# A change to a kernel

A Trainium2 kernel in raw Bass. Each change is traced through the code before it is run; then its result is given, and at the end why.

## The inputs

From the reference program:

~~~python
D_MODEL = 2048
BATCH = 1
SEQ = 256
DEPTH = 2
CHUNK = 64
N_A_LAYERS = DEPTH // 2
N_B_LAYERS = DEPTH - N_A_LAYERS
D_FF = 4 * D_MODEL
SSM_EXPAND = 2
D_INNER = SSM_EXPAND * D_MODEL
SSM_HEAD_DIM = 64
SSM_HEADS = D_INNER // SSM_HEAD_DIM
SSM_GROUPS = 8
SSM_STATE = 128
SSM_CONV = 4
CONV_DIM = D_INNER + 2 * SSM_GROUPS * SSM_STATE
IN_PROJ_DIM = 2 * D_INNER + 2 * SSM_GROUPS * SSM_STATE + SSM_HEADS
DIFF_HEAD_DIM = 128
DIFF_HEADS = D_MODEL // (2 * DIFF_HEAD_DIM)
DIFF_V_DIM = 2 * DIFF_HEAD_DIM
Q_BLOCK = 128
EPS = 1e-5
kernel_name = "yoco_mamba2_diff_attn_trunk"
_drawn_inputs = setup_inputs
def setup_inputs(seed: int = 0) -> dict:
    key = jax.random.key(seed)
    ks = jax.random.split(key, 26)
    f32 = jnp.float32
    def nrm(k, shape, scale):
        return jax.random.normal(k, shape, f32) * scale
    def gain(k, shape):
        return 1.0 + 0.02 * jax.random.normal(k, shape, f32)
    u = jax.random.uniform(ks[8], (N_A_LAYERS, SSM_HEADS), f32)
    dt0 = jnp.maximum(jnp.exp(u * (math.log(0.1) - math.log(0.001)) + math.log(0.001)), 1e-4)
    dt_bias = dt0 + jnp.log(-jnp.expm1(-dt0))
    a_log = jnp.log(jax.random.uniform(ks[9], (N_A_LAYERS, SSM_HEADS), f32, 1.0, 16.0))
    return {
        "x": jax.random.normal(ks[0], (BATCH, SEQ, D_MODEL), f32),
        "mlp_norm_w": gain(ks[1], (DEPTH, D_MODEL)),
        "w_up": nrm(ks[2], (DEPTH, D_MODEL, D_FF), D_MODEL ** -0.5),
        "w_down": nrm(ks[3], (DEPTH, D_FF, D_MODEL), D_FF ** -0.5),
        "ssm_norm_w": gain(ks[4], (N_A_LAYERS, D_MODEL)),
        "ssm_w_in": nrm(ks[5], (N_A_LAYERS, D_MODEL, IN_PROJ_DIM), D_MODEL ** -0.5),
        "ssm_conv_w": nrm(ks[6], (N_A_LAYERS, SSM_CONV, CONV_DIM), SSM_CONV ** -0.5),
        "ssm_conv_b": nrm(ks[7], (N_A_LAYERS, CONV_DIM), 0.02),
        "ssm_dt_bias": dt_bias,
        "ssm_a_log": a_log,
        "ssm_d": gain(ks[10], (N_A_LAYERS, SSM_HEADS)),
        "ssm_out_norm_w": gain(ks[11], (N_A_LAYERS, D_INNER)),
        "ssm_w_out": nrm(ks[12], (N_A_LAYERS, D_INNER, D_MODEL), D_INNER ** -0.5),
        "kv_norm_w": gain(ks[13], (D_MODEL,)),
        "w_kv": nrm(ks[14], (D_MODEL, 2 * D_MODEL), D_MODEL ** -0.5),
        "k_norm_w": gain(ks[15], (DIFF_HEAD_DIM,)),
        "attn_norm_w": gain(ks[16], (N_B_LAYERS, D_MODEL)),
        "w_q": nrm(ks[17], (N_B_LAYERS, D_MODEL, D_MODEL), D_MODEL ** -0.5),
        "q_norm_w": gain(ks[18], (N_B_LAYERS, DIFF_HEAD_DIM)),
        "lam_q1": nrm(ks[19], (N_B_LAYERS, DIFF_HEAD_DIM), 0.1),
        "lam_k1": nrm(ks[20], (N_B_LAYERS, DIFF_HEAD_DIM), 0.1),
        "lam_q2": nrm(ks[21], (N_B_LAYERS, DIFF_HEAD_DIM), 0.1),
        "lam_k2": nrm(ks[22], (N_B_LAYERS, DIFF_HEAD_DIM), 0.1),
        "subln_w": gain(ks[23], (N_B_LAYERS, DIFF_V_DIM)),
        "w_o": nrm(ks[24], (N_B_LAYERS, D_MODEL, D_MODEL), D_MODEL ** -0.5),
    }
def setup_inputs(seed=0):
    import zlib
    import numpy as np
    out = dict(_drawn_inputs(seed))
    spreads = {}
    factors = {'mlp_norm_w': 2.732,
     'ssm_d': 4.763,
     'ssm_out_norm_w': 3.509,
     'kv_norm_w': 6.789,
     'k_norm_w': 8.0,
     'attn_norm_w': 8.0,
     'q_norm_w': 8.0,
     'lam_k1': 2.73,
     'subln_w': 7.95}
    for name, (base, spread) in spreads.items():
        noise = np.random.default_rng([zlib.crc32(name.encode()), seed]).standard_normal(out[name].shape)
        drawn = base * np.exp(spread * noise) if base else spread * noise
        out[name] = __import__('jax').numpy.asarray(drawn.astype(out[name].dtype))
    for name, factor in factors.items():
        out[name] = (out[name] * factor).astype(out[name].dtype)
    return out
~~~

## The kernel

This version passes the check below. Parts that the changes do not touch are left out, as marked.

~~~python
import math
import numpy as np
import concourse.bass as bass
import concourse.mybir as mybir
from contextlib import ExitStack
F32 = mybir.dt.float32
F32R = mybir.dt.float32r
ALU = mybir.AluOpType
ACT = mybir.ActivationFunctionType
AX = mybir.AxisListType
P = 128
SEQ, D, FF = 256, 2048, 8192
TT = SEQ // P
KT = D // P
NB = 512
INNER, HEADS, HP, GROUPS = 4096, 64, 64, 8
HG = HEADS // GROUPS
GC = INNER // GROUPS
CH = 64
TAPS = 4
CT = (INNER + 2 * GROUPS * P) // P
# ... lines 22 to 66 left out
    first = FRESH_UNITS if c == 0 else UP_UNITS
# ... lines 68 to 88 left out
C_CONV, C_CBIAS, C_NORM = 0, TAPS * CT, (TAPS + 1) * CT
# ... lines 90 to 107 left out
class Chain:
    def __init__(self, eng, sem):
        self.eng, self.sem, self.n, self.base = eng, sem, 0, 0
# ... lines 111 to 114 left out
    def count(self, ins):
        ins.then_inc(self.sem, 1)
        self.n += 1
        return self.n
    def after(self, n):
        self.eng.wait_ge(self.sem, self.base + n)
    def enter(self, i, first, per):
        self.before = self.n
# ... lines 123 to 140 left out
def trunk(nc, x, mlp_norm_w, w_up, w_down, ssm_norm_w, ssm_w_in, ssm_conv_w, ssm_conv_b, ssm_dt_bias,
# ... lines 142 to 144 left out
    with ctx:
        def sb(name, shape, dt=F32):
            return ctx.enter_context(nc.sbuf_tensor(name, shape, dt))
        sems = {}
        def sem(name):
            if name not in sems:
                sems[name] = ctx.enter_context(nc.semaphore(name))
            return sems[name]
# ... lines 153 to 164 left out
        colv = sb("colv", [P, 6, HEADS])
# ... lines 166 to 185 left out
        xraw = view(1024).rearrange("p (t c) -> p t c", t=TT)
        bcx = view(512).rearrange("p (i t) -> p i t", i=2)
        bct = view(512).rearrange("p (i t) -> p i t", i=2)
        cvx = view(1024).rearrange("p (i t) -> p i t", i=4)
        th = view(512).rearrange("p (i t) -> p i t", i=2)
# ... lines 191 to 196 stand in the diff
        cb = view(384)
        lamv = view(4 * P, 0).rearrange("p (n c) -> p n c", n=4)
# ... lines 199 to 230 left out
        channels = (qT.rearrange("p s t -> p (s t)"), s1.rearrange("p s k -> p (s k)"))
        acc = [ctx.enter_context(nc.psum_tensor(f"acc{i}", [P, TT, NB], F32)) for i in range(2)]
# ... lines 233 to 238 stand in the diff
        halves = (acc[0], acc[1])
        form_bank = {"P1": aux[0][:, 0, :], "P5": aux[0][:, 1, :], "P6": aux[1][:, 0, :], "P7": aux[1][:, 1, :],
                     "P2": acc[0][:, 0, :], "P4": acc[0][:, 1, :], "P3": acc[1][:, 0, :]}
# ... lines 242 to 244 left out
        wo_banks = (acc[0], acc[1], aux[1], aux[0])
        out_banks = (acc[0], acc[1], aux[0], aux[1])
        rows_dram = nc.dram_tensor("decay_rows", [HEADS, SEQ], F32).ap()
        conv_w = lambda j, ct: col(par, ct + (C_CONV + j * CT))
        conv_b = lambda ct: col(par, ct + C_CBIAS)
        param = lambda c: col(par, c)
        def to_channels(bank):
            return lambda i, t: bank[:, i // 2, (i % 2) * SEQ + t * P:(i % 2) * SEQ + (t + 1) * P]
        def turned_tile(bank, i):
            return bank[:, i // 2, (i % 2) * SEQ:(i % 2 + 1) * SEQ]
# ... lines 255 to 257 left out
        def squares(ap):
            return ap.rearrange("p (b i) -> p b i", i=32)
        x_banks = (acc[1], aux[0], aux[1], acc[0])
        block = ctx.enter_context(nc.Block())
        @block.sync
        def _(sp):
            x_v = x[0].rearrange("(t p) c -> p t c", p=P)
            def load(pos, off, parts):
                wait(sp, sem("lo_made"), pos.done(off) - RING)
                dst = raw[:, pos.raw_slot(off), :].rearrange("p (c k n) -> p c k n", c=len(parts), k=parts[0].shape[1])
                for c, src in enumerate(parts):
                    sp.dma_start(dst[:, c], src).then_inc(sem(f"raw_in{pos.raw_slot(off)}"), 32 // len(parts))
# ... lines 270 to 287 left out
            def group(g, first=False):
                pos = Pos(IN0, g, PER_GROUP)
                for j in range(4):
                    if first and j == 3:
                        param_rows()
                    load(pos, j, [w_in[:, 4 * j:4 * j + 4, one(g * P + (2 * INNER + i * GROUPS * P), P)] for i in range(2)])
                blocks(pos, 4, w_in, g * GC + INNER, 8)
                blocks(pos, 12, w_in, g * GC, 8)
# ... lines 296 to 301 left out
            def mlp(layer, base, load0):
# ... lines 303 to 309 left out
                def direct_load(n, src):
                    sp.wait_ge(sem("lo_made"), direct[n] + 1)
                    slot = (load0 + n) % RING
                    sp.dma_start(raw[:, slot, :].rearrange("p (k n) -> p k n", k=2), src).then_inc(sem(f"raw_in{slot}"), 32)
# ... lines 314 to 359 left out
        def _(pe):
# ... lines 361 to 371 left out
            def piece(pos, off, ps, ncol, kt, first, last):
                pe.wait_ge(sem("lo_made"), pos.done(off))
# ... lines 374 to 401 left out
            def transposes(dst, src, tiles=4):
                for i in range(tiles):
                    for t in range(TT):
                        tr = pe.transpose(dst(i, t), src(i, t), ident[:, :])
                return tr
            pe.wait_ge(sem("ident_made"), 2)
            pe.wait_ge(sem("norm_in"), 16)
            pe.transpose(acc[0][:, 0, 0:KT], prow[0:KT, 3, :], ident[0:KT, 0:KT]).then_inc(sem("norm_turned"), 1)
            def turn_x(i):
# ... lines 411 to 413 left out
                transposes(to_channels(x_banks[i]), lambda c, t: h[:, t, (4 * i + c) * P:(4 * i + c + 1) * P]).then_inc(sem("x_turned"), 1)
            def dt_product(i):
                pe.wait_ge(sem("lo_made"), 1)
                pe.wait_ge(sem("x_split"), i + 1)
                o = acc[1][0:HEADS, 0, 0:SEQ]
# ... lines 419 to 427 left out
            for i in range(20):
                pe.transpose(acc[1][:, 1, 0:P], ident[:, :], ident[:, :])
# ... lines 430 to 432 left out
            def turn_dt_and_params():
                pe.wait_ge(sem("dtT_made"), 1)
                for t in range(TT):
                    tr = pe.transpose(acc[1][:, 1, t * HEADS:(t + 1) * HEADS], dtT[0:HEADS, t * P:(t + 1) * P], ident[0:HEADS, 0:HEADS])
# ... lines 437 to 439 left out
                c = 0
                for r, n in enumerate(ROWS):
# ... lines 442 to 452 stand in the diff
                        xk = xtok[:, 2 * (k % 2):2 * (k % 2) + 2, t, k // 2, :]
                        for q in range(2):
                            mm = pe.matmul(aux[1][q * CH:(q + 1) * CH, t, c].rearrange("p (j c) -> p j c", j=2),
                                           m0[:, k, t * P + q * CH:t * P + (q + 1) * CH], xk, start=True, stop=True)
                mm.then_inc(sem("y_ready"), 1)
            def decays():
# ... lines 459 to 461 left out
                    pe.matmul(aux[1][0:HEADS, 0, t * P:(t + 1) * P], da[:, t, :], kmat[:, 4, :], start=True, stop=True)
                o = lambda n: aux[1][:, 1, n * HEADS:(n + 1) * HEADS]
# ... lines 464 to 482 stand in the diff
                        piece(pos, j, acc[0], NB, RA + 2 * (j - 4), j == 4, j == 11)
                    else:
                        piece(pos, j, acc[1], NB, RA + 2 * (j - 12), j == 12, j == 19)
                    if j == 1 and first:
                        turn_dt_and_params()
                    if j == 3 and first:
                        rs_over_partitions()
                    if j == 6 and first:
# ... lines 491 to 512 stand in the diff
                    pe.wait_ge(sem("gate_lo"), GROUPS - 2)
                    pe.wait_ge(sem("x_read"), GROUPS)
# ... lines 515 to 526 stand in the diff
                for k in range(2):
                    for t in range(TT):
# ... lines 529 to 597 left out
            def turn_q(r):
                pe.wait_ge(sem("q_normed"), r + 1)
                transposes(to_channels(aux[1]), lambda i, t: kq[:, t, i * P:(i + 1) * P]).then_inc(sem("q_turned"), 1)
# ... lines 601 to 630 left out
            def turn_o(r):
                pe.wait_ge(sem("o_normed"), r + 1)
                transposes(to_channels(aux[0]), lambda i, t: ob[:, t, i * P:(i + 1) * P]).then_inc(sem("o_turned"), 1)
# ... lines 634 to 696 left out
        def _(act_e):
# ... lines 698 to 703 left out
            def hi(pos, off):
                a.wait_ge(sem(f"raw_in{pos.raw_slot(off)}"), pos.turn(off) * 32)
                wait(a, sem("w_used"), pos.done(off) - RING)
                a.activation(whi[:, pos.slot(off), :], raw[:, pos.raw_slot(off), :], ACT.Copy).then_inc(sem("hi_made"), 1)
# ... lines 708 to 713 left out
            a.activation(par[:, N_SSM:N_SSM + KT], acc[0][:, 0, 0:KT], ACT.Copy).then_inc(sem("norm_made"), 1)
# ... lines 715 to 724 left out
            def start(j):
                if j == 0:
                    x_squares(0)
                if j == 1:
                    x_squares(1)
                    a.wait_ge(sem("w_used"), 1)
                    a.activation(dtT[0:HEADS, :], acc[1][0:HEADS, 0, 0:SEQ], ACT.Copy).then_inc(sem("dtT_made"), 1)
# ... lines 732 to 734 left out
                if j == 3:
                    a.wait_ge(sem("dt_abs"), 1)
                    a.activation(dts[:, 2, :], dts[:, 1, :], ACT.Exp, scale=-1.0).then_inc(sem("dt_exp"), 1)
                if j == 4:
                    a.wait_ge(sem("par_turned"), 1)
                    a.activation(par[:, 0:C_NORM], aux[1][:, 0, 0:C_NORM], ACT.Copy, scale=0.5)
                    a.activation(par[:, N_MLP0:N_SUB], aux[1][:, 0, N_MLP0:N_SUB], ACT.Copy).then_inc(sem("par_made"), 1)
                    a.activation(par[:, N_SUB:], aux[1][:, 0, N_SUB:PARAMS], ACT.Copy, scale=1.0 - LAMBDA_INIT).then_inc(sem("par_made"), 1)
# ... lines 743 to 748 left out
                if j == 8:
                    a.wait_ge(sem("decays_ready"), 1)
                    a.activation(rowsb[0:HEADS, :], aux[1][0:HEADS, 0, 0:SEQ], ACT.Copy).then_inc(sem("rows_made"), 1)
                    a.activation(colv[:, 0:4, :].rearrange("p n h -> p (n h)"), aux[1][:, 1, 0:4 * HEADS], ACT.Copy)
                    a.activation(colv[:, 4:6, :].rearrange("p n h -> p (n h)"), aux[1][:, 1, 4 * HEADS:6 * HEADS], ACT.Exp).then_inc(sem("decays_read"), 1)
            def gate_hi(r):
                a.wait_ge(sem("g_channels"), r * 64 + 64)
                for i in range(4):
# ... lines 757 to 778 stand in the diff
                    ins.then_inc(sem("g_normed"), 1)
            def read_x_product(dst, ps, n):
                for t in range(TT):
                    ins = a.activation(dst[:, t, :], ps[:, t, 0:n], ACT.Copy, scale=x_rs[:, t:t + 1])
                return ins
            def group(g, first, second=False):
                pos = Pos(IN0, g, PER_GROUP)
                for j in range(PER_GROUP):
# ... lines 787 to 793 stand in the diff
                        for i in range(2):
                            ct = g + (INNER // P + i * GROUPS)
                            ins = a.activation(bct[:, i, :], bcx[:, i, :], ACT.Identity,
                                               bias=conv_b(ct), scale=conv_w(3, ct))
                        ins.then_inc(sem("bc_tap"), 1)
                    if j == 10:
# ... lines 800 to 802 left out
                        a.activation(th, bct, ACT.Tanh).then_inc(sem("bc_tanh"), 1)
                    if not first:
                        tail(j, g - 1)
                    if j == 14:
                        a.wait_ge(sem("cb_ready"), g + 1)
                        if not first:
                            a.wait_ge(sem("y_ready"), g)
                        a.activation(cb, aux[0][:, 1, 0:3 * P], ACT.Copy).then_inc(sem("cb_read"), 1)
                    if j == 15:
                        if first:
                            a.wait_ge(sem("x_rstd"), 1)
# ... lines 814 to 831 stand in the diff
            group(1, False, True)
            with a.Fori(2, GROUPS) as g:
                group(g, False)
# ... lines 835 to 842 left out
            def resid_hi(n, turned, targets, signal="turned_hi"):
                a.wait_ge(sem("spread"), turned * 64)
                for region, w in targets:
                    for i in range(4):
                        ins = a.activation(squares(st[:, region + 4 * n + i, 0, :]), channel_tiles[turned % 2][:, i], ACT.Copy, scale=param(w + 4 * n + i))
                ins.then_inc(sem(signal), 1)
# ... lines 849 to 855 stand in the diff
                if i == 24:
                    gate_hi(GROUPS - 1)
# ... lines 858 to 862 left out
            def mlp(layer, base, load0, R, T, T_carry, before, after):
# ... lines 864 to 871 left out
                def form_hi(unit, form, made):
                    i = form_buffer[form]
                    if form in ("P1", "P2", "P3"):
                        a.wait_ge(sem(f"quad_in{i}"), 32 * (made + 1))
                    else:
                        a.wait_ge(sem("t_made"), 4 * made + {"P5": 1, "P7": 2, "P6": 3, "P4": 4}[form])
                    a.wait_ge(sem("w_used"), unit + 1 - RING)
                    a.activation(whi[:, unit % RING, :], quad[:, i, :], ACT.Copy).then_inc(sem("hi_made"), 1)
                def first_form(unit, made, free, n):
# ... lines 881 to 892 left out
                def sums_hi(n, made, src):
                    a.wait_ge(sem("sums_made"), 5 * layer + made)
                    a.activation(st[:, SX + n:SX + n + 4, 0, :], src.rearrange("p t c -> p (t c)").rearrange("p (f x) -> p f x", f=4),
                                 ACT.Copy).then_inc(sem("sums_hi"), 1)
                for c in range(4):
                    for p, (at, units) in enumerate(chunk_pairs(c)):
                        start = base + chunk_start(c) + at
                        made = 15 * layer + formed(c, p)
# ... lines 901 to 947 left out
            def read_q(r):
                a.wait_ge(sem("w_used"), Pos(ATT0, r, PER_PAIR).done(23))
                a.wait_ge(sem("k_turned"), r + 1)
                read_scaled(lambda t: kq[:, t, :], acc[1]).then_inc(sem("q_read"), 1)
            def make_qT(r):
                a.wait_ge(sem("q_turned"), r + 1)
                a.activation(qT, whole(aux[1]), ACT.Copy, scale=param(N_Q)).then_inc(sem("qT_made"), 1)
# ... lines 955 to 985 left out
            def pair(j, first):
                pos = Pos(ATT0, j, PER_PAIR)
                for i in range(PER_PAIR):
# ... lines 989 to 1022 left out
                    if i == (20 if first else 19):
# ... lines 1024 to 1026 left out
                        read_scaled(lambda t: kq[:, t, :], acc[0]).then_inc(sem("k_read"), 1)
# ... lines 1028 to 1054 left out
        def _(v):
            link = Chain(v, sem("v_chain"))
            def lo(pos, off):
                v.wait_ge(sem("hi_made"), pos.done(off))
                s = pos.slot(off)
                v.tensor_tensor(wlo[:, s, :], raw[:, pos.raw_slot(off), :], whi[:, s, :].bitcast(F32), ALU.subtract).then_inc(sem("lo_made"), 1)
# ... lines 1061 to 1072 left out
            def lambda_sums():
                v.wait_ge(sem("lam_in"), 4 * 16)
                for i in range(2):
                    last = v.tensor_tensor(lamt[:, i, :], lamv[:, 2 * i, :], lamv[:, 2 * i + 1, :], ALU.mult)
                link(last)
                v.tensor_reduce(lam_s, lamt, AX.X, ALU.add).then_inc(sem("lam_summed"), 1)
# ... lines 1079 to 1084 left out
            def start(j):
# ... lines 1086 to 1089 left out
                if j == 2:
# ... lines 1091 to 1101 left out
                    ins.then_inc(sem("dt_read"), 1)
                    v.wait_ge(sem("dt_read"), 1)
# ... lines 1104 to 1116 left out
                if j == 6:
                    for n in (7, 5, 3):
                        link(v.scalar_tensor_tensor(tm(7), tm(7), 1.0 / n, tm(6), ALU.add, ALU.mult))
                if j == 7:
                    link(v.scalar_tensor_tensor(tm(7), tm(7), 1.0, tm(5), ALU.add, ALU.mult))
                    link(v.tensor_scalar(tm(1), tm(0), 0.0, None, ALU.max))
                    link(v.scalar_tensor_tensor(dt[:, :, :].rearrange("p t h -> p (t h)"), tm(7), 2.0, tm(1), ALU.mult, ALU.add))
# ... lines 1124 to 1128 left out
                if j == 10:
                    v.wait_ge(sem("decays_read"), 1)
                    link(v.tensor_tensor(colv[:, 4, :], colv[:, 4, :], dt[:, 0, :], ALU.mult))
# ... lines 1132 to 1135 left out
            def conv(pairs):
                made, last = [0, 0], [None, None]
                for sh in range(1, TAPS):
                    for i, (dst, src, ct) in enumerate(pairs):
                        if sh > 1:
                            link.after(made[i])
                        last[i] = v.scalar_tensor_tensor(dst[:, sh:], src[:, 0:SEQ - sh], conv_w(TAPS - 1 - sh, ct), dst[:, sh:], ALU.mult, ALU.add)
                        if sh < TAPS - 1:
                            made[i] = link.count(last[i])
# ... lines 1145 to 1152 stand in the diff
                every = cols(table, r * HG, HG).rearrange("p (k a) -> p a k", a=2)[:, half]
                return every.unsqueeze(2).unsqueeze(3).to_broadcast([P, 4, 2, 32])
# ... lines 1155 to 1158 left out
            heads = lambda ap: ap.rearrange("p (h c) -> p h c", h=HG)
            def gate_lo(r):
                v.wait_ge(sem("gate_hi"), r + 1)
                for i in range(4):
                    kt = r * 4 + (RB + i)
                    ins = v.scalar_tensor_tensor(squares(one_tile(st, kt, 1)), g_tiles[:, i], param(r * 4 + (N_OUT + i)),
# ... lines 1165 to 1189 stand in the diff
                        for half in range(2):
                            v.tensor_tensor(in_order(gbuf[:, t, :], half), heads_tok(t, half), half_heads(dskip[:, :], r, half), ALU.mult)
                    for half in range(2):
                        ins = v.tensor_tensor(in_order(xe, half), heads_tok(0, half), half_heads(colv[:, 4, :], r, half), ALU.mult)
                    ins.then_inc(sem("x_skip"), 1)
                    v.wait_ge(sem("x_skip"), r + 1)
                    for t in range(TT):
# ... lines 1197 to 1218 stand in the diff
            def group(g, first, second=False):
# ... lines 1220 to 1227 stand in the diff
                        v.wait_ge(sem("w_used"), pos.done(3))
                        if first:
                            v.wait_ge(sem("rs_row_made"), 1)
                        v.tensor_tensor(bcx, aux[0][:, :, 0:SEQ], rs_row[:, :].unsqueeze(1).to_broadcast([P, 2, SEQ]), ALU.mult).then_inc(sem("bc_read"), 1)
                    if j == 9:
# ... lines 1233 to 1239 stand in the diff
                        v.tensor_tensor(rows, rows, from_token, ALU.add).then_inc(sem("exponents"), 1)
# ... lines 1241 to 1252 stand in the diff
                group(g, False)
                link.leave(GROUPS - 2)
            def add_resid(n, pos, last, scaled, ps):
                v.wait_ge(sem("w_used"), pos.done(last))
                hb = h[:, :, n * NB:(n + 1) * NB]
                if not scaled:
                    v.tensor_tensor(hb, ps[:, :, :], hb, ALU.add).then_inc(sem("resid_added"), 1)
                    return
                for t in range(TT):
                    ins = v.scalar_tensor_tensor(hb[:, t], ps[:, t, :], h_rs[:, t:t + 1], hb[:, t], ALU.mult, ALU.add)
                ins.then_inc(sem("resid_added"), 1)
            def turn(src, n, parity):
                wait(v, sem("spread_out"), (n - 2) * 16)
                v.transpose(squares_t[parity].rearrange("p (t q k i) -> p t k q i", q=4, k=4, t=TT),
                            src.rearrange("p t (k q i) -> p t k q i", k=4, q=4)).then_inc(sem("turned"), 1)
# ... lines 1268 to 1270 left out
            def resid_lo(n, turned, targets, ready=None, signal="turned_lo"):
                v.wait_ge(sem(ready[0] if ready else "turned_hi"), ready[1] if ready else turned)
                for region, w in targets:
                    for i in range(4):
                        kt = region + 4 * n + i
                        ins = v.scalar_tensor_tensor(squares(st[:, kt, 1, :]), channel_tiles[turned % 2][:, i], param(w + 4 * n + i),
                                                     squares(st[:, kt, 0, :].bitcast(F32)), ALU.mult, ALU.subtract)
                ins.then_inc(sem(signal), 1)
            def resid_ms(squared):
                v.wait_ge(sem("h_squared"), squared)
                link(v.tensor_reduce(h_ms, h_ss.rearrange("p (t n) -> p t n", t=TT), AX.X, ALU.add))
                return mean_eps(h_ms, h_ms, D, EPS)
# ... lines 1283 to 1289 stand in the diff
                if i == 24:
                    gate_lo(GROUPS - 1)
# ... lines 1292 to 1297 left out
            def add_half(layer, n, unit):
                half = n % 2
                v.wait_ge(sem("w_used"), unit + 1)
                v.tensor_tensor(sums[half], halves[half][:, :, :], sums[half], ALU.add).then_inc(sem("half_read"), 1)
            def add_down(layer, c, n, R, unit):
# ... lines 1303 to 1305 left out
                for t in range(TT):
                    ins = v.scalar_tensor_tensor(hb[:, t], sums[n % 2][:, t, :], h_rs[:, t:t + 1], hb[:, t], ALU.mult, ALU.add)
                ins.then_inc(sem("resid_added"), 1)
            def mlp(layer, base, load0, R, T, T_carry, before, after, prev, squared):
# ... lines 1310 to 1321 left out
                def t1_t3(made):
                    v.wait_ge(sem("quad_in1"), 32 * (made + 1))
                    v.tensor_tensor(quad[:, 0, :], quad[:, 1, :], quad[:, 0, :], ALU.subtract).then_inc(sem("t_made"), 1)
                    v.wait_ge(sem("quad_in3"), 32 * (made + 1))
                    v.tensor_tensor(quad[:, 1, :], quad[:, 3, :], quad[:, 1, :], ALU.subtract).then_inc(sem("t_made"), 1)
                def t2(made):
                    v.wait_ge(sem("t_made"), 4 * made + 1)
                    v.tensor_tensor(quad[:, 0, :], quad[:, 3, :], quad[:, 0, :], ALU.subtract).then_inc(sem("t_made"), 1)
                def t4(made):
                    v.wait_ge(sem("t_made"), 4 * made + 3)
                    v.tensor_tensor(quad[:, 2, :], quad[:, 2, :], quad[:, 0, :], ALU.subtract).then_inc(sem("t_made"), 1)
                def add_forms(unit, made):
                    v.wait_ge(sem("form_copied"), made + 1)
# ... lines 1335 to 1339 left out
                    v.tensor_tensor(c22, form_bank["P5"], u3, ALU.add).then_inc(sem("forms_read"), 1)
                    v.wait_ge(sem("forms_read"), made + 1)
                def token_sums(dst, a11, a12, a21, a22):
                    f = dst.rearrange("p t c -> p (t c)").rearrange("p (f x) -> p f x", f=4)
                    s1, s2, s3, s4 = (f[:, i].rearrange("p (k b i) -> p k b i", k=2, i=32) for i in range(4))
                    made = link.count(v.tensor_tensor(s1, a21, a22, ALU.add))
# ... lines 1346 to 1359 left out
                def sums_lo(n, made, src):
                    v.wait_ge(sem("sums_hi"), 5 * layer + made)
# ... lines 1362 to 1378 left out
                for c in range(4):
                    for p, (at, units) in enumerate(chunk_pairs(c)):
                        start = base + chunk_start(c) + at
                        made = 15 * layer + formed(c, p)
# ... lines 1383 to 1468 left out
            def normalise(count, signal):
                v.wait_ge(sem("kq_rstd"), count)
# ... lines 1471 to 1583 left out
            for t in range(TT):
                v.wait_ge(sem("last_ready"), t + 1)
                last = h[:, t, 3 * NB:]
                v.scalar_tensor_tensor(last, halves[1][:, t, :], h_rs[:, t:t + 1], last, ALU.mult, ALU.add).then_inc(sem("last_added"), 1)
        @block.gpsimd
        def _(gp):
# ... lines 1590 to 1632 left out
            def rows_of(g):
                src = rows_dram[one(g * HG, HG), :]
                gp.dma_start(m0, src.unsqueeze(0).to_broadcast([P, HG, SEQ])).then_inc(sem("row_in"), 16)
# ... lines 1636 to 1638 left out
            def mask_cb(g):
                gp.wait_ge(sem("cb_read"), g + 1)
                keep(cb.rearrange("p (n l) -> p n l", l=P)[:, 0:3:2, :], [[0, TT], [1, P]], 0, -1, 0.0, "cb_masked")
# ... lines 1642 to 1644 left out
            def x_back(r):
                gp.wait_ge(sem("x_out"), r * 16 + 16)
# ... lines 1647 to 1652 stand in the diff
            def g_back(r):
                gp.wait_ge(sem("g_out"), r * 16 + 16)
                for q in range(4):
                    gp.dma_start(zg[32 * q:32 * q + 32].rearrange("c t f -> c (t f)").rearrange("c (b f) -> c b f", f=P),
                                 gate_dram[:, :, :, q, :].rearrange("t b c f -> c (t b) f")).then_inc(sem("g_channels"), 16)
# ... lines 1658 to 1670 stand in the diff
            x_back(GROUPS - 1)
            gate_rstd(GROUPS - 1)
            g_out(GROUPS - 1)
            g_back(GROUPS - 1)
# ... lines 1675 to 1695 left out
            def kq_rstd(count):
                gp.wait_ge(sem("kq_ms"), count)
# ... lines 1698 to 1736 left out
~~~

## The check

Each version is built for the chip and then run in the instruction-level simulator with its race detector on. The run must end, and the outputs must be finite and agree with the reference within bounds. A version can fail by a data race, a semaphore race, a deadlock, NaN or inf, wrong values, a read of memory that it has not written, or a refusal by the build. The simulator fills memory that was never written with NaN and refuses most reads of bytes that still belong to an earlier tile.

## Change 1, to the kernel above

~~~diff
--- before.py
+++ after.py
@@ -191,6 +191,7 @@
         gbuf = view(1024).rearrange("p (t c) -> p t c", t=TT)
         xdt = view(1024).rearrange("p (t c) -> p t c", t=TT)
         xtok = xdt.rearrange("p t c -> p (t c)").rearrange("p (q t k c) -> p q t k c", q=4, t=TT, k=4)
+        x_raw_tiles = xraw.rearrange("p t c -> p (t c)").rearrange("p (b k i) -> p k b i", k=4, i=32)
         g_tiles = zg.rearrange("p t c -> p (t c)").rearrange("p (b k i) -> p k b i", k=4, i=32)
         m0 = view(2048).rearrange("p (h l) -> p h l", h=HG)
         xe, off = view(512), view(512)
@@ -233,6 +234,7 @@
         aux = [ctx.enter_context(nc.psum_tensor(f"aux{i}", [P, TT, NB], F32)) for i in range(2)]
         spread_dram = nc.dram_tensor("spread", [2, TT, 4, 32, 4, P], F32).ap()
         gate_dram = nc.dram_tensor("gate", [TT, 4, 32, 4, P], F32).ap()
+        x_raw_dram = nc.dram_tensor("x_raw", [TT, 4, 32, 4, P], F32).ap()
         back_dram = nc.dram_tensor("back", [4, 32, 4, 2 * P], F32).ap()
         keys_dram = nc.dram_tensor("keys", [TT, 4, 32, 4, P], F32).ap()
         banks = acc + aux
@@ -442,11 +444,16 @@
                     tr = pe.transpose(aux[1][:, 0, c:c + n], prow[0:n, r, :], ident[0:n, 0:n])
                     c += n
                 tr.then_inc(sem("par_turned"), 1)
-            def scan(r):
+            def scan(r, bc):
                 pe.wait_ge(sem("xdt_made"), r + 1)
                 pe.wait_ge(sem("m_made"), r + 1)
                 pe.wait_ge(sem("z_read"), r + 1)
-                pe.matmul(acc[1][:, 0, :], cb[:, P:2 * P], xe, start=True, stop=True)
+                pe.wait_ge(sem("bc_read"), bc)
+                if isinstance(r, int) and r == 0:
+                    pe.wait_ge(sem("decays_read"), 1)
+                else:
+                    pe.wait_ge(sem("y_read"), r)
+                pe.matmul(aux[0][:, 0, :], cb[:, P:2 * P], xe, start=True, stop=True)
                 for k in range(HG):
                     c = slice(k * HP, (k + 1) * HP)
                     for t in range(TT):
@@ -464,19 +471,17 @@
                 for n, k, t in ((0, 0, 0), (1, 1, 0), (2, 0, 1), (3, 1, 1), (4, 2, 0), (5, 3, 1)):
                     mm = pe.matmul(o(n), kmat[:, k, :], da[:, t, :], start=True, stop=True)
                 mm.then_inc(sem("decays_ready"), 1)
-            def group(g, first):
+            def group(g, first, second=False):
                 pos = Pos(IN0, g, PER_GROUP)
                 for j in range(PER_GROUP):
-                    if j == 0:
-                        if not first:
-                            pe.wait_ge(sem("cb_read"), g)
+                    if j == 0 and not first:
+                        pe.wait_ge(sem("cb_read"), g)
+                        if not second:
+                            pe.wait_ge(sem("off_scaled"), g - 1)
                     if j == 4 and not first:
                         pe.wait_ge(sem("x_read"), g)
-                    if j == 12:
-                        if first:
-                            pe.wait_ge(sem("dt_read"), 1)
-                        else:
-                            pe.wait_ge(sem("off_scaled"), g)
+                    if j == 12 and first:
+                        pe.wait_ge(sem("dt_read"), 1)
                     if j < 4:
                         bc_piece(pos, j)
                     elif j < 12:
@@ -491,22 +496,16 @@
                         pe.wait_ge(sem("par_made"), 2)
                         pe.wait_ge(sem("rs_row_made"), 1)
                         decays()
-                    if j == 8 and not first:
-                        scan(g - 1)
+                    if j == 10 and not first:
+                        scan(g - 1, g + 1)
                     if j == 10:
                         pe.wait_ge(sem("bc_conv"), g + 1)
                         b, c = bct[:, 0, :], bct[:, 1, :]
                         pe.matmul(aux[0][:, 1, 0:SEQ], b[:, 0:P], c, start=True, stop=True)
                         pe.matmul(aux[0][:, 1, SEQ:SEQ + P], b[:, P:], c[:, P:], start=True, stop=True).then_inc(sem("cb_ready"), 1)
-                    if j == 14:
-                        pe.wait_ge(sem("x_read"), g + 1)
-                        if first:
-                            pe.wait_ge(sem("decays_read"), 1)
-                        else:
-                            pe.wait_ge(sem("y_read"), g)
-                        transposes(to_channels(aux[1]), lambda i, t: xraw[:, t, i * P:(i + 1) * P]).then_inc(sem("x_raw_turned"), 1)
             group(0, True)
-            with pe.Fori(1, GROUPS) as g:
+            group(1, False, True)
+            with pe.Fori(2, GROUPS) as g:
                 group(g, False)
             for i, (n, kt) in enumerate(OUT_ORDER):
                 if i == 0:
@@ -515,12 +514,13 @@
                 if n == 0 and kt in (24, 28):
                     pe.wait_ge(sem("gate_lo"), GROUPS - 1 if kt == 24 else GROUPS)
                 if n == 1 and kt == 0:
-                    pe.wait_ge(sem("y_read"), GROUPS)
+                    pe.wait_ge(sem("z_read"), GROUPS)
                 if n == 2 and kt == 0:
                     pe.wait_ge(sem("cb_read"), GROUPS)
+                    pe.wait_ge(sem("y_read"), GROUPS)
                 piece(Pos(OUT0), i, out_banks[n], NB, RB + kt, kt == 0, kt == 30)
-                if i == 9:
-                    scan(GROUPS - 1)
+                if i == 11:
+                    scan(GROUPS - 1, GROUPS)
             def direct_piece(unit, ps, kt, starts, last):
                 pe.wait_ge(sem("lo_made"), unit + 1)
                 hi, lo = (v[:, unit % RING, :].rearrange("p (k n) -> p k n", k=2) for v in (whi, wlo))
@@ -757,22 +757,32 @@
                     ins = a.activation(squares(one_tile(st, r * 4 + (RB + i), 0)), g_tiles[:, i], ACT.Copy, scale=param(r * 4 + (N_OUT + i)))
                 ins.then_inc(sem("gate_hi"), 1)
             def tail(j, r):
-                if j == 1:
+                if j == 0:
+                    a.wait_ge(sem("x_raw_turned"), r * 64 + 64)
+                    for i in range(4):
+                        ct = r * 4 + i
+                        a.activation(squares(cvx[:, i, :]), x_raw_tiles[:, i], ACT.Identity,
+                                     bias=conv_b(ct), scale=conv_w(3, ct)).then_inc(sem("x_tap"), 1)
+                if j == 2:
+                    a.wait_ge(sem("x_conv_lin"), r * 4 + 2)
+                    a.wait_ge(sem("bc_conv"), r + 1)
+                    a.activation(th, cvx[:, 0:2, :], ACT.Tanh).then_inc(sem("x_tanh"), 1)
+                if j == 3:
                     a.wait_ge(sem("x_conv_lin"), r * 4 + 4)
                     a.wait_ge(sem("x_conv"), r * 2 + 1)
                     a.activation(th, cvx[:, 2:4, :], ACT.Tanh).then_inc(sem("x_tanh"), 1)
-                if j == 5:
+                if j == 6:
                     a.wait_ge(sem("w_used"), Pos(IN0, r, PER_GROUP).done(19))
                     wait(a, sem("gate_lo"), r)
                     for t in range(TT):
                         ins = a.activation(zg[:, t, :], acc[1][:, t, :], ACT.Tanh, scale=x_rh[:, t:t + 1])
                     ins.then_inc(sem("z_tanh"), 1)
-                if j == 15:
+                if j == 16:
                     a.wait_ge(sem("gated"), r + 1)
                     for t in range(TT):
                         ins = a.activation(zg[:, t, :], gbuf[:, t, :], ACT.Square, accum_out=g_ss[:, t:t + 1])
                     ins.then_inc(sem("g_squared"), 1)
-                if j == 17:
+                if j == 18:
                     a.wait_ge(sem("g_rstd"), r + 1)
                     for t in range(TT):
                         ins = a.activation(gbuf[:, t, :], gbuf[:, t, :], ACT.Copy, scale=g_rs[:, t:t + 1])
@@ -787,7 +797,7 @@
                     hi(pos, j)
                     if first:
                         start(j)
-                    if j == 4 and not first and not second:
+                    if j == 5 and not first and not second:
                         gate_hi(g - 2)
                     if j == 8:
                         a.wait_ge(sem("bc_read"), g + 1)
@@ -814,18 +824,9 @@
                         a.wait_ge(sem("w_used"), pos.done(11))
                         read_x_product(xraw, acc[0], NB).then_inc(sem("x_read"), 1)
                     if j == 18:
-                        a.wait_ge(sem("x_raw_turned"), g + 1)
-                        for i in range(4):
-                            ct = g * 4 + i
-                            a.activation(cvx[:, i, :], turned_tile(aux[1], i), ACT.Identity,
-                                         bias=conv_b(ct), scale=conv_w(3, ct)).then_inc(sem("x_tap"), 1)
-                    if j == 17:
                         a.wait_ge(sem("exponents"), g + 1)
                         a.activation(m0, m0, ACT.Relu, scale=-1.0).then_inc(sem("clamped"), 1)
                     if j == 19:
-                        a.wait_ge(sem("x_conv_lin"), g * 4 + 2)
-                        a.wait_ge(sem("bc_conv"), g + 1)
-                        a.activation(th, cvx[:, 0:2, :], ACT.Tanh).then_inc(sem("x_tanh"), 1)
                         a.wait_ge(sem("clamped"), g + 1)
                         a.activation(m0, m0, ACT.Exp, scale=-1.0).then_inc(sem("decay_made"), 1)
             group(0, True)
@@ -849,7 +850,7 @@
             to_mlp0, to_att, to_mlp1 = [(RA, N_MLP0)], [(RA, N_KV), (RC, N_ATT)], [(RA, N_MLP1)]
             for i in range(len(OUT_ORDER)):
                 hi(Pos(OUT0), i)
-                if i == 4:
+                if i == 5:
                     gate_hi(GROUPS - 2)
                 if i != 8:
                     tail(i if i < 8 else i - 1, GROUPS - 1)
@@ -1145,8 +1146,19 @@
                 return last
             def conv_x(r, i0):
                 v.wait_ge(sem("x_tap"), r * 4 + (i0 + 2))
-                for ins in conv([(cvx[:, i, :], turned_tile(aux[1], i), r * 4 + i) for i in (i0, i0 + 1)]):
-                    ins.then_inc(sem("x_conv_lin"), 1)
+                made = {}
+                for sh in range(1, TAPS):
+                    for edge in (0, 1):
+                        for i in (i0, i0 + 1):
+                            dst, src, w = squares(cvx[:, i, :]), x_raw_tiles[:, i], conv_w(TAPS - 1 - sh, r * 4 + i)
+                            dst, src = (dst[:, 1:, 0:sh], src[:, :7, 32 - sh:]) if edge else (dst[:, :, sh:], src[:, :, 0:32 - sh])
+                            if sh > 1:
+                                link.after(made[edge, i])
+                            ins = v.scalar_tensor_tensor(dst, src, w, dst, ALU.mult, ALU.add)
+                            if sh < TAPS - 1:
+                                made[edge, i] = link.count(ins)
+                            elif edge:
+                                ins.then_inc(sem("x_conv_lin"), 1)
             def by_head(table, r):
                 return cols(table, r * HG, HG).unsqueeze(2).to_broadcast([P, HG, HP])
             def half_heads(table, r, half):
@@ -1165,25 +1177,27 @@
                                                  squares(one_tile(st, kt, 0).bitcast(F32)), ALU.mult, ALU.subtract)
                 ins.then_inc(sem("gate_lo"), 1)
             def tail(j, r):
-                if j == 0:
+                if j in (0, 1):
+                    conv_x(r, 2 * j)
+                if j == 2:
                     v.wait_ge(sem("x_tanh"), r * 2 + 1)
                     v.scalar_tensor_tensor(cvx[:, 0:2, :], th, 1.0, cvx[:, 0:2, :], ALU.add, ALU.mult).then_inc(sem("x_conv"), 1)
-                if j == 1:
+                if j == 3:
                     v.wait_ge(sem("decay_made"), r + 1)
                     v.wait_ge(sem("cb_masked"), r + 1)
                     both = m0.rearrange("p h (t l) -> p h t l", t=TT)
                     within = cb.rearrange("p (n l) -> p n l", l=P)[:, 0:3:2, :]
                     v.tensor_tensor(both, both, within.unsqueeze(1).to_broadcast([P, HG, TT, P]), ALU.mult).then_inc(sem("m_made"), 1)
-                if j == 2:
+                if j == 4:
                     v.wait_ge(sem("x_tanh"), r * 2 + 2)
                     v.scalar_tensor_tensor(cvx[:, 2:4, :], th, 1.0, cvx[:, 2:4, :], ALU.add, ALU.mult).then_inc(sem("x_conv"), 1)
                     v.wait_ge(sem("x_conv"), r * 2 + 2)
                     v.transpose(gbuf.rearrange("p t c -> p (t c)").rearrange("p (b t k i) -> p k t b i", b=4, t=TT, k=4),
                                 cvx.rearrange("p k (t b i) -> p k t b i", t=TT, b=4)).then_inc(sem("x_squares"), 1)
-                if j == 6:
+                if j == 7:
                     v.wait_ge(sem("z_tanh"), r + 1)
                     v.scalar_tensor_tensor(zg, zg, 1.0, acc[1][:, :, :], ALU.add, ALU.mult).then_inc(sem("z_read"), 1)
-                if j == 8:
+                if j == 10:
                     v.wait_ge(sem("x_tokens"), r * 64 + 64)
                     v.wait_ge(sem("dskip_in"), 16)
                     for t in range(TT):
@@ -1197,22 +1211,22 @@
                         for half in range(2):
                             ins = v.tensor_tensor(heads_tok(t, half), heads_tok(t, half), half_heads(dt[:, t, :], r, half), ALU.mult)
                     ins.then_inc(sem("xdt_made"), 1)
-                if j == 13:
+                if j == 14:
                     v.wait_ge(sem("y_ready"), r + 1)
                     v.tensor_tensor(heads(off), heads(acc[1][:, 0, :]), by_head(colv[:, 5, :], r), ALU.mult).then_inc(sem("off_scaled"), 1)
                     v.tensor_tensor(gbuf, aux[1][:, :, :], gbuf, ALU.add).then_inc(sem("y_summed"), 1)
                     v.wait_ge(sem("off_scaled"), r + 1)
                     v.wait_ge(sem("y_summed"), r + 1)
                     v.tensor_tensor(gbuf[:, 1, :], gbuf[:, 1, :], off, ALU.add).then_inc(sem("y_read"), 1)
-                if j == 14:
+                if j == 15:
                     v.wait_ge(sem("y_read"), r + 1)
                     for t in range(TT):
                         ins = v.scalar_tensor_tensor(gbuf[:, t, :], gbuf[:, t, :], x_rs[:, t:t + 1], zg[:, t, :], ALU.mult, ALU.mult)
                     ins.then_inc(sem("gated"), 1)
-                if j == 16:
+                if j == 17:
                     v.wait_ge(sem("g_squared"), r + 1)
                     mean_eps(g_ms, g_ss, GC, 4 * EPS).then_inc(sem("g_ms"), 1)
-                if j == 17:
+                if j == 18:
                     v.wait_ge(sem("g_normed"), r + 1)
                     v.transpose(xdt.rearrange("p t c -> p (t c)").rearrange("p (t q k i) -> p t k q i", t=TT, q=4, k=4),
                                 gbuf.rearrange("p t (k q i) -> p t k q i", k=4, q=4)).then_inc(sem("g_turned"), 1)
@@ -1220,8 +1234,12 @@
                 pos = Pos(IN0, g, PER_GROUP)
                 for j in range(PER_GROUP):
                     lo(pos, j)
-                    if j == 4 and not first and not second:
+                    if j == 5 and not first and not second:
                         gate_lo(g - 2)
+                    if j == 15:
+                        v.wait_ge(sem("x_read"), g + 1)
+                        v.transpose(cvx.rearrange("p i l -> p (i l)").rearrange("p (t q k i) -> p t k q i", t=TT, q=4, k=4),
+                                    xraw.rearrange("p t (k q i) -> p t k q i", k=4, q=4)).then_inc(sem("raw_squares"), 1)
                     if not first:
                         tail(j, g - 1)
                     if j == 7:
@@ -1233,7 +1251,7 @@
                         v.wait_ge(sem("bc_tap"), g + 1)
                         conv([(bct[:, i, :], bcx[:, i, :], g + (INNER // P + i * GROUPS))
                               for i in range(2)])[1].then_inc(sem("bc_conv_lin"), 1)
-                    if j == 16:
+                    if j == 17:
                         v.wait_ge(sem("row_in"), g * 16 + 16)
                         from_token = cols3(colv, 0, 4, g * HG).rearrange("p c h -> p h c").unsqueeze(3).to_broadcast([P, HG, 4, CH])
                         rows = m0.rearrange("p h (c l) -> p h c l", c=4)
@@ -1241,12 +1259,10 @@
                     if j == 10:
                         v.wait_ge(sem("bc_tanh"), g + 1)
                         v.scalar_tensor_tensor(bct, th, 1.0, bct, ALU.add, ALU.mult).then_inc(sem("bc_conv"), 1)
-                    if j in (18, 19):
-                        conv_x(g, 2 * (j - 18))
                     if first:
                         start(j)
             group(0, True)
-            GROUP_LINKS = 12
+            GROUP_LINKS = 20
             group(1, False, True)
             with v.Fori(2, GROUPS) as g:
                 link.enter(g, 2, GROUP_LINKS)
@@ -1283,7 +1299,7 @@
             to_mlp0, to_att, to_mlp1 = [(RA, N_MLP0)], [(RA, N_KV), (RC, N_ATT)], [(RA, N_MLP1)]
             for i in range(len(OUT_ORDER)):
                 lo(Pos(OUT0), i)
-                if i == 4:
+                if i == 5:
                     gate_lo(GROUPS - 2)
                 if i != 8:
                     tail(i if i < 8 else i - 1, GROUPS - 1)
@@ -1647,6 +1663,14 @@
                 for b in range(4):
                     gp.dma_start(xtok[32 * b:32 * b + 32].rearrange("i q t k c -> i q (t k c)"),
                                  back_dram[:, :, b, :].rearrange("q i f -> i q f")).then_inc(sem("x_tokens"), 16)
+            def x_raw_spread(g):
+                gp.wait_ge(sem("raw_squares"), g + 1)
+                gp.dma_start(x_raw_dram.rearrange("t b c q f -> (b c) t (q f)"),
+                             cvx.rearrange("p i l -> p (i l)").rearrange("p (t f) -> p t f", t=TT)).then_inc(sem("x_raw_out"), 16)
+                gp.wait_ge(sem("x_raw_out"), g * 16 + 16)
+                for q in range(4):
+                    gp.dma_start(xraw[32 * q:32 * q + 32].rearrange("c t f -> c (t f)").rearrange("c (b f) -> c b f", f=P),
+                                 x_raw_dram[:, :, :, q, :].rearrange("t b c f -> c (t b) f")).then_inc(sem("x_raw_turned"), 16)
             def g_out(r):
                 gp.wait_ge(sem("g_turned"), r + 1)
                 gp.dma_start(gate_dram.rearrange("t b c q f -> (b c) t (q f)"), xdt).then_inc(sem("g_out"), 16)
@@ -1658,13 +1682,15 @@
             gp.wait_ge(sem("decays_read"), 1)
             rows_of(0)
             mask_cb(0)
+            x_raw_spread(0)
             for g in range(1, GROUPS):
                 x_out(g - 1)
                 x_back(g - 1)
                 gp.wait_ge(sem("y_ready"), g)
                 rows_of(g)
+                mask_cb(g)
+                x_raw_spread(g)
                 gate_rstd(g - 1)
-                mask_cb(g)
                 g_out(g - 1)
                 g_back(g - 1)
             x_out(GROUPS - 1)
~~~

### Trace

1. The hunks in order.
   - Views: `x_raw_tiles` over `xraw`, and DRAM `x_raw_dram`.
   - PE `scan(r, bc)`: the state product goes to `aux[0][:, 0, :]` instead of `acc[1][:, 0, :]`, with waits on `bc_read` and on `decays_read` or `y_read`.
   - PE `group`: the `off_scaled` wait moves from j 12 to j 0 with count g-1, scan moves from j 8 to 10, the PE turn of raw x is removed, and group 1 is peeled.
   - PE output loop: bank 1 waits `z_read`, bank 2 also waits `y_read`, scan moves to i 11.
   - ScalarE: tail steps are renumbered, x taps move to tail j 0, and gate_hi and clamp/exp steps shift.
   - VectorE: `conv_x` is rewritten on 32-wide squares, tail steps shift, `raw_squares` is new at j 15, and `GROUP_LINKS` goes 12 to 20.
   - GpSimd: `x_raw_spread` is added, and `mask_cb(g)` moves ahead of `gate_rstd`.

2. Does the new path of raw x deliver every byte? [TT,4,32,4,P] is 2·4·32·4·128 = 131072 elements, which equals 128·1024 of `cvx`. One DMA writes it on 16 and waits `g * 16 + 16`, then four DMAs of 32 partitions add 64. ScalarE waits `r * 64 + 64`, the full count for group r. At g=0 these are 16 and 64, at g=3 64 and 256, at g=7 128 and 512. The next group's spread DMAs are issued on `raw_squares` g+2, which follows the ScalarE tail, so they cannot fill the earlier count.

3. Does `conv_x` compute the shifts? With b as the block index, main part `dst[:, :, sh:]` takes `src[:, :, 0:32 - sh]`, and edge `dst[:, 1:, 0:sh]` takes `src[:, :7, 32 - sh:]`. For sh=3, block 1 elements 0..2 read block 0 elements 29..31, which is right. Eight blocks of 32 cover 256 tokens, and block 0's head has no past. Main and edge regions overlap across shifts: sh=2 main covers 2..31 and sh=1 edge covers 0. Element 1 of a block is written by sh=1 main and then sh=2 edge. Edge at sh=2 waits `made[1, i]`, counted after `made[0, i]` on the chain, since edge 1 is issued after edge 0 for both i. Main at sh=3 starts at 3. Main at sh=2 waits `made[0, i]` and touches element 2 up, disjoint from edge 0..0 of sh=1. Edge at sh=3 covers 0..2 and waits the sh=2 edge count, later than the sh=2 main. Each order closes.

4. Do the link counts agree with 20? Each `conv_x` counts 2 shifts × 2 edges × 2 tiles = 8, so two calls give 16. The bc conv gives 2·2 = 4. The total is 20. Previously it was 4+4+4 = 12. `x_conv_lin` is raised twice per call, 4 per group, matching `r * 4 + 2` and `r * 4 + 4`.

5. Can the new order deadlock? In group 1, PE at j 10 runs `scan(0, 2)`: it needs `xdt_made` 1 from VectorE tail j 10, which follows `lo(10)` and waits `x_tokens` 64, supplied by GpSimd x_back(0). It needs `m_made` (tail 3), `z_read` (tail 7) and `bc_read` 2 (j 7), all earlier in the VectorE stream. `cb_ready` follows on `bc_conv` at VectorE j 10. GpSimd then takes y_ready 1, rows_of(1), mask_cb(1) on cb_read 2 (ScalarE j 14), and x_raw_spread(1) on raw_squares 2 (VectorE j 15). Then gate_rstd(0) waits a value produced at VectorE j 17, before ScalarE tail 18 needs its answer. The row data needed at VectorE j 17 is queued earlier. In the output loop tail(10) runs at i=11, and scan follows piece 11. No cycle appears.

6. Is the new home of the state product free? `aux[0]` bank 0 holds bc pieces until `bc_read` g+1, which scan awaits. The next bc_piece that overwrites it, in group g at j 0, waits `off_scaled` g-1, whose scan was in group g-1. That is consistent with a reader of `aux[0]`.

7. Who reads the state product? VectorE tail j 14 is printed with an unchanged operand: `v.tensor_tensor(heads(off), heads(acc[1][:, 0, :]), by_head(colv[:, 5, :], r), ALU.mult).then_inc(sem("off_scaled"), 1)`. It reads `acc[1]` bank 0, while scan writes `aux[0]` bank 0. Could `acc[1]` alias it? `acc{i}` and `aux{i}` are separate psum tensors, held in one context, so it cannot.

8. What is in `acc[1]` then? Take group 1, r=0. PE order is piece 10, scan(0) raising `y_ready` to 1, the cb products, piece 11, then pieces 12 to 19 by `piece(pos, j, acc[1], NB, ..., j == 12, j == 19)`. The old `else: pe.wait_ge(sem("off_scaled"), g)` at j 12 is removed, leaving only `dt_read` for the first group. Pieces 12 and up wait `lo_made` of their own units.

9. Is the read at VectorE tail 14 ordered with those writes? VectorE issues lo(12), lo(13), lo(14), then waits `y_ready` >= 1, which is raised before piece 12. So PE may be writing pieces 12, 13 and 14 into `acc[1]` bank 0 on partitions 0-127 while VectorE reads the same bytes. Does `w_used` help? The printed VectorE line waits only `y_ready`. ScalarE's ring wait in hi(14) reaches only units a ring length back, not piece 14 itself, and the piece for unit 14 is released by VectorE's own lo(14), directly ahead of the read. Nothing in PE then awaits `off_scaled` 1 before it. The pair stays unordered. The Trainium skill's PSUM page says TensorE and another engine on one bank and quadrant at once is a collision error.

10. Is it repeated? Groups 2 to 7 have the same shape. In the output loop, bank 1 (`acc[1]`) now waits only `z_read` 8. Tail 14 there also reads `acc[1]`. Besides the race, `off` takes partial z sums instead of the state product, so values would also be wrong.

11. Weighing: the raw-x path, counts and waits hold. The stale operand `acc[1][:, 0, :]` makes the read race with piece 14 in group 1, long before any output is compared. The forecast is that the race detector stops the run on that PSUM bank, with wrong values behind it.

Verdict before the run: it fails with a data race (chance of passing: 3 in 100).

### Result

The version failed with a data race.

~~~text
PsumBankConflict: PSUM bank conflict (core 0): DVE READ(acc1) and the earlier PE WRITE(acc1) both use PSUM bank 2, partitions 0-31, and nothing orders them: the earlier instruction is PE instruction #636 and engine DVE is only synchronized with PE instructions through #620.
Prior Instruction I-2454 :  PE Matmult out=[dt.float32@acc1_set:[[1024, 128], [1, 512]]] in=[dt.float32r@w_lo_set+1024:[[4096, 128], [1, 512]], dt.float32r@stationary_set:[[24576, 128], [1, 128]]] start_tensor_calc=False stop_tensor_calc=False tile_size=(128, 128) tile_position=(0, 0) 
Current Instruction I-15414 : DVE TensorTensor wait:S[y_ready]>=1 out=[dt.float32@work_set+9216:[[10624, 128], [1, 512]]] in=[dt.float32@acc1_set:[[1024, 128], [1, 512]], dt.float32@colv_set+320:[[384, 128], [1, 8], [0, 64]]] op=AluOpType.mult  update:S[off_scaled]++1
~~~

## Trying a fix

Steps 7 to 9 found it: the DVE TensorTensor waiting `S[y_ready]>=1` reads `acc1` at tail 14, unordered with PE instruction #636, a z piece in bank 2; DVE is synchronized only through #620. The read must follow `scan` to `aux[0][:, 0, :]`.

~~~diff
--- before.py
+++ after.py
@@ -1214,5 +1214,5 @@
                 if j == 14:
                     v.wait_ge(sem("y_ready"), r + 1)
-                    v.tensor_tensor(heads(off), heads(acc[1][:, 0, :]), by_head(colv[:, 5, :], r), ALU.mult).then_inc(sem("off_scaled"), 1)
+                    v.tensor_tensor(heads(off), heads(aux[0][:, 0, :]), by_head(colv[:, 5, :], r), ALU.mult).then_inc(sem("off_scaled"), 1)
                     v.tensor_tensor(gbuf, aux[1][:, :, :], gbuf, ALU.add).then_inc(sem("y_summed"), 1)
                     v.wait_ge(sem("off_scaled"), r + 1)
~~~

The read then takes the state product after `y_ready`. The next `bc_piece` into that bank waits `off_scaled` g-1, and the output loop's bank 2 waits `y_read` 8, so both reuses are ordered. `acc[1]` is free after `z_read`, which `scan` awaits before piece 12. No count or space changes. The remaining risk is a fault hidden behind the first one, in the new raw-x path or the output order, whose lines are partly left out; a pass is likely. Chance of passing: 89 in 100.

The patched version passed the check.

The pass confirms that the multiply's operand was the fault and shows no second one in the simulator; the patched version was not run on a chip. The patch cures the fault: `y_ready` now covers the bytes read, and no wait is added. It gives up nothing of the change. The raw-x path and the moved waits passed only together with this line, so none is proven alone.

## Why change 1 failed

The deciding rule is in the Trainium skill's PSUM page: TensorE writing and VectorE reading one bank and quadrant together raises `PSUM_COLLISION` and corrupts the read. Before the change, `pe.wait_ge(sem("off_scaled"), g)` kept piece 12 out of `acc[1]` until the multiply had read it. The fault is real on the chip too, and even without overlap the multiply would scale z data as the state product (not run).

The trace in hindsight. The forecast was right. Steps 7 to 9 decided it: the stale operand, then the removed `off_scaled` wait and the lone `y_ready` wait. The write in the message is likely of piece 12 or 13, which step 9 lists beside piece 14. Step 9's ring argument rests on `RING`, and step 10's output-loop read on `OUT_ORDER`, both left out. The wrong values in step 10 were not seen in the failing run, which stopped at the race. Some details that decide nothing are wrong. Step 1 says that the exp step shifts: only the clamp moves, from j 17 to 18, and the `Exp` of `m0` stays at j 19. Step 3's example of an overlap, sh=2 main on 2..31 and sh=1 edge on 0, names disjoint regions; an overlap is at element 1, as its next sentence says. Step 10's "partial z sums" is only one case: a read before piece 12 finds the whole z of the group before.

To carry over. When a matmul result moves to another PSUM bank, check that every reader's operand moves too, and for each wait removed from the old bank list who still reads that bank.
